# A change to a kernel

A Trainium2 kernel in Tile. Each change is traced through the code before it is run; then its result is given, and at the end why.

## The inputs

From the reference program:

~~~python
D_MODEL = 1024
BATCH = 1
SEQ = 2048
DEPTH = 1
GRID_W = 64
CTX_LEN = 256
D_MIX = D_MODEL
C_CONV = D_MIX // 2
CONV_K = 31
N_HEADS = 8
QK_NOPE = 64
QK_ROPE = 32
V_DIM = 64
Q_LORA = 384
KV_LORA = 256
D_FF = 2816
FFN_K = 3
Q_BLOCK = 128
ROPE_THETA = 10000.0
LN_EPS = 1e-5
ALPHA = (2 * DEPTH) ** 0.25
BETA = (8 * DEPTH) ** -0.25
D_IN = 2 * C_CONV + Q_LORA + KV_LORA + QK_ROPE
SOFTMAX_SCALE = (QK_NOPE + QK_ROPE) ** -0.5
kernel_name = 'hybrid_conformer_mla_convffn_prefix_ctx'
_drawn_inputs = setup_inputs
def setup_inputs(seed: int = 0) -> dict:
    key = jax.random.key(seed)
    ks = jax.random.split(key, 32)
    L = DEPTH
    def nrm(k, shape, s):
        return s * jax.random.normal(k, shape, jnp.float32)
    return {
        'x': nrm(ks[0], (BATCH, SEQ, D_MODEL), 1.0),
        'c': nrm(ks[1], (BATCH, D_MODEL), 1.0),
        'ctx': nrm(ks[2], (BATCH, CTX_LEN, D_MODEL), 1.0),
        'c_ctx': nrm(ks[3], (D_MODEL,), 1.0),
        'w_ada': nrm(ks[4], (L, D_MODEL, 6 * D_MODEL), D_MODEL ** -0.5),
        'b_ada': nrm(ks[5], (L, 6 * D_MODEL), 0.02),
        'w_in': nrm(ks[6], (L, D_MODEL, D_IN), D_MODEL ** -0.5),
        'conv_dw_w': nrm(ks[7], (L, CONV_K, C_CONV), CONV_K ** -0.5),
        'conv_dw_b': nrm(ks[8], (L, C_CONV), 0.02),
        'conv_ln_g': 1.0 + nrm(ks[9], (L, C_CONV), 0.05),
        'conv_ln_b': nrm(ks[10], (L, C_CONV), 0.02),
        'q_norm_g': 1.0 + nrm(ks[11], (L, Q_LORA), 0.05),
        'w_uq': nrm(ks[12], (L, Q_LORA, N_HEADS * (QK_NOPE + QK_ROPE)), Q_LORA ** -0.5),
        'kv_norm_g': 1.0 + nrm(ks[13], (L, KV_LORA), 0.05),
        'w_ukv': nrm(ks[14], (L, KV_LORA, N_HEADS * (QK_NOPE + V_DIM)), KV_LORA ** -0.5),
        'w_o': nrm(ks[15], (L, D_MIX, D_MODEL), BETA * D_MIX ** -0.5),
        'b_o': nrm(ks[16], (L, D_MODEL), 0.02),
        'ln1_g': 1.0 + nrm(ks[17], (L, D_MODEL), 0.05),
        'ln1_b': nrm(ks[18], (L, D_MODEL), 0.02),
        'w_up': nrm(ks[19], (L, D_MODEL, 2 * D_FF), D_MODEL ** -0.5),
        'ffn_dw_w': nrm(ks[20], (L, FFN_K, 2 * D_FF), FFN_K ** -0.5),
        'ffn_dw_b': nrm(ks[21], (L, 2 * D_FF), 0.02),
        'w_down': nrm(ks[22], (L, D_FF, D_MODEL), BETA * D_FF ** -0.5),
        'b_down': nrm(ks[23], (L, D_MODEL), 0.02),
        'ln2_g': 1.0 + nrm(ks[24], (L, D_MODEL), 0.05),
        'ln2_b': nrm(ks[25], (L, D_MODEL), 0.02),
    }
def setup_inputs(seed=0):
    import zlib
    import numpy as np
    out = dict(_drawn_inputs(seed))
    spreads = {}
    factors = {'ctx': 8.0,
     'c_ctx': 3.424,
     'b_ada': 3.515,
     'conv_dw_b': 8.0,
     'conv_ln_g': 7.313,
     'conv_ln_b': 37.085,
     'q_norm_g': 8.0,
     'w_uq': 3.331,
     'kv_norm_g': 8.0,
     'b_o': 5.384,
     'ln1_b': 2.825,
     'ffn_dw_b': 7.625,
     'b_down': 5.432,
     'ln2_b': 2.812}
    for name, (base, spread) in spreads.items():
        noise = np.random.default_rng([zlib.crc32(name.encode()), seed]).standard_normal(out[name].shape)
        drawn = base * np.exp(spread * noise) if base else spread * noise
        out[name] = __import__('jax').numpy.asarray(drawn.astype(out[name].dtype))
    for name, factor in factors.items():
        out[name] = (out[name] * factor).astype(out[name].dtype)
    return out
~~~

## The kernel

This version passes the check below. Parts that the changes do not touch are left out, as marked.

~~~python
import math
from contextlib import ExitStack
import numpy as np
import concourse.bass as bass
import concourse.tile as tile
from concourse import mybir
from concourse.masks import make_identity
from concourse._compat import with_exitstack
F32 = mybir.dt.float32
F32R = mybir.dt.float32r
F16 = mybir.dt.float16
AF = mybir.ActivationFunctionType
# ... lines 13 to 15 left out
DRAM = bass.MemoryType.DRAM
P = 128
D = 1024
KB = D // P
SEQ = 2048
NT = SEQ // P
# ... lines 22 to 29 left out
FF = 2816
NF = FF // P
NFH = NF // 2
EPS = 1e-5
ALPHA = 2.0 ** 0.25
SCALE = 96.0 ** -0.5
SHIFT = 14.0 * math.log(2.0)
HT = SEQ // 2
VH = 272
PC = (("", "", "", "ABC"),) * 4
DRS = ((4, 4, 3, 3), (4, 3, 3, 3), (0, 0, 0, 0))
DRQ = (7, 18)
P2D = (0, 1, 1)
PB = (2, 4, 3)
KN = (1152, 1664, 4)
LFB = 4
WQB = 9
# ... lines 47 to 53 stand in the diff
OPL = 1
WS0 = 2
OPV = (((0, 1, 2), (0, 1, 2)), ((), (0, 1, 2, 3)))
LNC = 9
MAN = ("PE", "Activation")
MANA = "all"
MANW = ("PE", "Activation")
MANU = ("DVE",)
MAND = ("SP", "Activation")
OI = (3, 12)
CTS = 4
CY = 2
W5C = 11
W5D = (2, 2, 2)
W5E = (1, 1, 2)
@with_exitstack
def layer(ctx, tc, t, out):
    nc = tc.nc
    V, S, G, T = nc.vector, nc.scalar, nc.gpsimd, nc.tensor
    dma = nc.sync.dma_start
    adma = nc.scalar.dma_start
    def pool(es, name, bufs=1, space=None, side=None):
# ... lines 76 to 81 left out
    def sub_lo(eng, lo, full, hi):
        eng.tensor_tensor(lo, full, hi.bitcast(F32), op=ALU.subtract)
    def mm3(ps, lh, ll, rh, rl, first, last):
        T.matmul(ps, lhsT=lh, rhs=rh, start=first, stop=False)
        T.matmul(ps, lhsT=lh, rhs=rl, start=False, stop=False)
        T.matmul(ps, lhsT=ll, rhs=rh, start=False, stop=last)
    const = pool(ctx, "const")
    dram = pool(ctx, "dram", space=DRAM)
# ... lines 90 to 92 left out
    G.memset(mhalf, -0.5)
    ones = const.tile([P, P], F32, name="ones")
    G.memset(ones, 1.0)
# ... lines 96 to 104 left out
    stats_m = const.tile([P, NT, 2], F32, name="stats_m")
    rv_c = const.tile([P, 4], F32, name="rv_c")
    sc_c = const.tile([P, 4], F32, name="sc_c")
    G_c = const.tile([P, KB], F32, name="G_c")
    B_c = const.tile([P, KB], F32, name="B_c")
    d_lat = dram.tile([6, P, NKEY], F32, name="d_lat")
    d_q = dram.tile([NH, P, SEQ], F32, name="d_q")
    d_k = dram.tile([4, P, NKEY], F32, name="d_k")
    d_conv = dram.tile([4, P, SEQ], F32, name="d_conv")
    d_h2 = dram.tile([KB, P, SEQ], F32, name="d_h2")
    d_r2 = dram.tile([SEQ, D], F32, name="d_r2")
    d_attn = dram.tile([SEQ, NH, 64], F32, name="d_attn")
    d_vv = dram.tile([NH, P, NKB, 130], F16, name="d_vv")
    d_vec = dram.tile([2, P, D], F32, name="d_vec")
    d_v = dram.tile([4, P, 2, HT], F32, name="d_v")
    d_act = dram.tile([NF, P, SEQ], F32, name="d_act")
    d_b = dram.tile([2, 4, 4, P, 512], F32, name="d_b")
# ... lines 122 to 127 stand in the diff
        G.tensor_tensor(r, r, mhalf[:, 0:n], op=ALU.pow)
        return r
    def bn(pl, src, nchunk, mv):
        st = pl.tile([P, nchunk, 6], F32, tag="bnst", name="bnst", bufs=4)
        w = 512
        for i in range(nchunk):
            V.bn_stats(st[:, i, :], src[:, i * w:(i + 1) * w])
        V.bn_aggr(mv, st)
    e1 = ExitStack()
    ps1 = pool(e1, "ps1", space=PSUM)
    def ptile(name):
        return ps1.tile([P, 512], F32, tag="a", name=name, bufs=8)
    s2 = const.tile([P, KB, 2], F32, name="s2")
    S.activation(s2, c_col, AF.Silu)
    rst = const.tile([P, NT + 2], F32, name="rst")
    conv_es = ExitStack()
# ... lines 144 to 155 left out
    def x_load(n):
        src = t["ctx"][(n - NT) * P:(n - NT + 1) * P, :] if n >= NT else t["x"][n * P:(n + 1) * P, :]
        xts[n] = p1b.tile([P, D], F32, tag="xt", name="xt", bufs=3)
        dma(xts[n], src)
    def x_stats(n):
        bn(p1, xts[n], 2, mvx[:, n, :])
        V.tensor_scalar(rst[:, n:n + 1], mvx[:, n, 1:2], EPS, None, op0=ALU.add)
        G.tensor_tensor(rst[:, n:n + 1], rst[:, n:n + 1], mhalf[:, 0:1], op=ALU.pow)
    def x_norm(n):
        V.tensor_scalar(xts[n], xts[n], mvx[:, n, 0:1], rst[:, n:n + 1], op0=ALU.subtract, op1=ALU.mult)
    tx = {}
    def t_x(n):
        tx[n] = [ptile("xtr"), ptile("xtr")]
        for k in range(KB):
            T.transpose(tx[n][k // 4][:, (k % 4) * P:(k % 4 + 1) * P], xts[n][:, k * P:(k + 1) * P], ident)
    man1 = ExitStack()
    def region(m):
# ... lines 173 to 175 left out
        elif m:
# ... lines 177 to 185 left out
    def split_x(n, hf=None):
        if hf != 1:
            xs[n] = [p1b.tile([P, KB, P], F32R, tag=nm, name=nm, bufs=2) for nm in ("xh", "xl")]
        sl = slice(0, KB) if hf is None else slice(4 * hf, 4 * hf + 4)
        V.tensor_copy(xs[n][0][:, sl], xf[n][:, sl])
        sub_lo(G, xs[n][1][:, sl], xf[n][:, sl], xs[n][0][:, sl])
# ... lines 192 to 197 left out
    def mod_rows(c0, ps):
        pt = ptile("padt")
        mrow = p1.tile([P, 6 * P], F32, tag="z", name="mrow", bufs=2)[0:2, 0:512]
        S.copy(mrow, ps[0:2, :])
        yield
        for i in range(4):
            T.transpose(pt[:, 2 * i:2 * i + 2], mrow[:, i * P:(i + 1) * P], ident[0:2, 0:2])
# ... lines 205 to 209 left out
    dacc = [cvp.tile([P, 772], F32, tag="cyy", name="dacc", bufs=4)[:, 0:512] for _ in range(2)]
    for ci, c0 in enumerate((0, D, 512)):
        ps = ptile("pada")
        for k in range(KB):
            w = t2k("wada")
            dma(w, t["w_ada"][k * P:(k + 1) * P, c0:c0 + 512])
            T.matmul(ps[0:2, :], lhsT=s2[:, k, :], rhs=w, start=(k == 0), stop=(k == KB - 1))
            if mr is not None and k == 1:
                next(mr)
# ... lines 219 to 223 left out
            if k % 3 == 2:
                kd = ci * 2 + k // 3
                if kd < KB:
                    w = cvp.tile([P, 512], F32, tag="chn", name="wadad", bufs=3)
                    dma(w, t["w_ada"][kd * P:(kd + 1) * P, 1536:2048])
                    for m in range(2):
                        if kd == 0:
                            V.tensor_scalar(dacc[m], w, s2[:, kd, m:m + 1], None, op0=ALU.mult)
                        else:
                            V.scalar_tensor_tensor(dacc[m], w, s2[:, kd, m:m + 1], dacc[m], op0=ALU.mult, op1=ALU.add)
        mr = mod_rows(c0, ps)
        next(mr)
# ... lines 236 to 240 left out
    for kd in range(6, KB):
        w = cvp.tile([P, 512], F32, tag="chn", name="wadad", bufs=3)
        dma(w, t["w_ada"][kd * P:(kd + 1) * P, 1536:2048])
        for m in range(2):
            V.scalar_tensor_tensor(dacc[m], w, s2[:, kd, m:m + 1], dacc[m], op0=ALU.mult, op1=ALU.add)
    t_x(order[1])
    pt = ptile("padt")
    for i in range(4):
        for m in range(2):
            T.matmul(pt[:, 2 * i + m:2 * i + m + 1], lhsT=dacc[m][:, i * P:(i + 1) * P], rhs=ones[:, 0:1], start=True, stop=True)
    next(mr)
# ... lines 252 to 255 left out
    win = {nm: ([], []) for nm, *_ in WIN}
    def w_in_ld():
        for nm, c0, w, pl, alt in WIN:
            for hk in range(2):
                rows = slice(hk * 512, (hk + 1) * 512)
                if alt == 0:
# ... lines 262 to 264 left out
                    sv = [sv[:, kk, :] for kk in range(4)]
                else:
                    sv = []
                    for kk in range(4):
                        stg = t2k("stg") if hk == 0 else cvp.tile([P, 772], F32, tag="cyy", name="stg", bufs=4)[:, 0:512]
                        k = hk * 4 + kk
                        dma(stg[:, :w], t["w_in"][k * P:(k + 1) * P, c0:c0 + w])
                        sv.append(stg[:, :w])
                yield
                for kk in range(4):
                    h = pl.tile([P, w], F32R, name=f"w{nm}h{hk * 4 + kk}")
                    l = pl.tile([P, w], F32R, name=f"w{nm}l{hk * 4 + kk}")
                    S.copy(h, sv[kk])
                    sub_lo(V, l, sv[kk], h)
                    win[nm][0].append(h)
                    win[nm][1].append(l)
    bg = []
    def drip(n):
        while n > 0 and bg:
            r = next(bg[0], None)
            if r is None:
                bg.pop(0)
# ... lines 287 to 291 left out
    def ada_ld(j):
        q, hk = divmod(j, 2)
# ... lines 294 to 297 left out
    def ada_bg():
        nxt = ada_ld(0)
        yield 1
        fin = None
        for q in range(8):
            acc = cvp.tile([P, 772], F32, tag="cyy", name="macc", bufs=4)[:, 0:512]
            for hk in range(2):
# ... lines 305 to 307 left out
                for kk in range(4):
                    k = hk * 4 + kk
                    if k == 0:
                        S.activation(acc, w[:, kk, :], AF.Copy, scale=s2[:, k, 0:1])
                    else:
                        V.scalar_tensor_tensor(acc, w[:, kk, :], s2[:, k, 0:1], acc, op0=ALU.mult, op1=ALU.add)
                    yield 1
                    if kk == 3 and fin is not None:
                        next(fin, None)
            fin = ada_fin(q, 2 * D + q * 512, acc)
        for _ in range(2):
            yield 1
            yield 1
            next(fin, None)
# ... lines 322 to 326 left out
    def ada_fin(q, c0, acc):
        i, c = divmod(q, 2)
        pg = ptile("pgb")
        if i in (0, 3):
            T.matmul(pg, lhsT=ones, rhs=acc, start=True, stop=True)
# ... lines 332 to 336 left out
        else:
            for kk in range(4):
                T.matmul(pg[:, kk:kk + 1], lhsT=acc[:, kk * P:(kk + 1) * P], rhs=ones[:, 0:1], start=True, stop=True)
# ... lines 340 to 343 left out
    def vnorm_bg():
# ... lines 345 to 347 left out
        for _ in range(4):
# ... lines 349 to 352 left out
        for _ in range(4):
            yield 1
        for j in range(4):
            for k in range(2):
                T.matmul(pn[:, j:j + 1], lhsT=w[:, k, j * P:(j + 1) * P], rhs=ones[:, 0:1], start=(k == 0), stop=(k == 1))
        yield 1
        V.tensor_scalar(sc_c, pn[:, 0:4], 2.0 ** -20, 1e-30, op0=ALU.mult, op1=ALU.max)
        G.tensor_tensor(sc_c, sc_c, mhalf[:, 0:4], op=ALU.pow)
# ... lines 361 to 367 left out
        for j in range(4):
            dg = w[:, j // 2, (j % 2) * P:(j % 2 + 1) * P]
            T.matmul(pb[:, j * P:(j + 1) * P], lhsT=ones, rhs=dg, start=True, stop=True)
        yield 1
        S.copy(vsc, pb)
# ... lines 373 to 375 left out
    def conv_load(g, cvp):
        v = cvp.tile([P, 4, 2, VH], F32, tag="v", name="v", bufs=2)
        lo = g * 256 - 8
        hi = lo + VH
        a, b = max(lo, 0), min(hi, HT)
        if a > lo:
            G.memset(v[:, :, :, 0:a - lo], 0.0)
        if b < hi:
            G.memset(v[:, :, :, VH - (hi - b):], 0.0)
        for e in range(2):
            dma(v[:, :, e, a - lo:b - lo], d_v[:, :, e, a:b].rearrange("j p n -> p j n"))
        return v
    def conv_tap(cvp, onp, acc, src, wt, n, bias=None):
        if n == 0:
            if onp:
                S.activation(acc, src, AF.Identity, scale=wt, bias=0.0 if bias is None else bias)
            elif bias is None:
                V.tensor_scalar(acc, src, wt, None, op0=ALU.mult)
            else:
                V.tensor_scalar(acc, src, wt, bias, op0=ALU.mult, op1=ALU.add)
        elif onp:
            tm = cvp.tile([P, 258], F32, tag="cts", name="cts", bufs=CTS)[:, 0:acc.shape[-1]]
            S.activation(tm, src, AF.Copy, scale=wt)
            G.tensor_tensor(acc, acc, tm, op=ALU.add)
        else:
            V.scalar_tensor_tensor(acc, src, wt, acc, op0=ALU.mult, op1=ALU.add)
    def conv_bg(groups, cvp, ptile, pc):
        vn = None
        for g in groups:
# ... lines 405 to 411 left out
            cy = [cvp.tile([P, 772], F32, tag="cyy", name="cyy", bufs=4) for _ in range(4)]
# ... lines 413 to 424 left out
            for st_ in range(3):
                for j in range(4):
                    onp = "C" in pc[g][j]
                    if st_ == 0 and onp:
                        G.tensor_tensor(ys[j][:, 1, 0:256], ys[j][:, 0, 1:257], bs[j], op=ALU.add)
                    elif st_ == 0:
                        V.scalar_tensor_tensor(ys[j][:, 1, 0:256], ys[j][:, 0, 1:257], conv2b[:, 1, j:j + 1], bs[j],
                                               op0=ALU.add, op1=ALU.add)
                    elif st_ == 1:
                        (G if onp else V).tensor_tensor(v[:, j, 0, 1:], v[:, j, 0, 1:], v[:, j, 1, 1:], op=ALU.add)
                    else:
                        (G if onp else V).tensor_tensor(ys[j][:, 0, 0:256], ys[j][:, 0, 0:256], bs[j], op=ALU.add)
                yield 1
            for k in range(16):
                for j in range(4):
                    onp = "C" in pc[g][j]
                    acc, src, wt = ys[j][:, 1, 0:256], v[:, j, 0, k + 1:k + 257], convs[:, j, k:k + 1]
# ... lines 442 to 483 left out
        ps = ptile(name)
# ... lines 485 to 497 left out
    def z_rope(n):
# ... lines 499 to 502 left out
        if n < NT:
            tmp = p1.tile([P, 4, 16], F32, tag="rt", name="rt", bufs=2)
            cs, sn = rot[:, n, 0, :], rot[:, n, 1, :]
# ... lines 506 to 527 left out
        o = p1.tile([P, 6, P], F32, tag="lo", name="lo", bufs=1)
# ... lines 529 to 550 left out
    for _ in range(3):
# ... lines 552 to 581 left out
    def w2_alloc():
        for nm, kk, w in (("k", 2, 512), ("v", 2, 512), ("q", 3, NH * P)):
            wkv[nm] = [p3w.tile([P, kk, w], F32R, name=f"w{nm}{hl}") for hl in "hl"]
    def wk_prep():
        wkh, wkl = wkv["k"]
        for kk in range(2):
# ... lines 588 to 610 left out
    for q in range(NTT):
# ... lines 612 to 620 left out
        if q == NTT - 1:
            for nm, src in (("k", "w_uk"), ("v", "w_uv")):
                raw[nm] = p1b.tile([P, D], F32, tag="xt", name="raw", bufs=3).rearrange("p (k n) -> p k n", k=2)
# ... lines 624 to 694 left out
    def k_load(kst, h, rope, cs, dma=dma):
# ... lines 696 to 702 left out
    def v_load(h, dma=dma):
# ... lines 704 to 706 left out
    def q_load(h, q4, dma=dma):
# ... lines 708 to 722 left out
        sub_lo(V if nsp in LSV else G, l[:, :W], f[:, :W], h[:, :W])
# ... lines 724 to 730 left out
    def slot(fn=None):
# ... lines 732 to 781 left out
    for kind, g in stages:
        off, W = span(g)
        ntile = W // P
        if kind == "kv":
# ... lines 786 to 804 left out
            for i in range(ntile):
# ... lines 806 to 809 left out
                def fin_v(i=i, pv=pv, vst=vst, off=off, ntile=ntile):
                    pvv = pv.rearrange("p (h d) -> p h d", h=NH)
                    S.copy(vst[:, :, i, 0:64], pvv)
                    V.tensor_tensor(vst[:, :, i, 65:129], pvv, vst[:, :, i, 0:64], op=ALU.subtract)
                    if i == ntile - 1:
                        pre.append(lambda: dma(d_vv[:, :, off // P:off // P + ntile, :].rearrange("h p n d -> p h (n d)"),
# ... lines 816 to 819 left out
        else:
            while nsp < nuse + 3:
                ahead()
            cq = [lats.pop((g, k)) for k in range(3)]
            if g == 3:
                for a in range(KC):
                    pre.append(lambda a=a: k_load(kst0, 0, False, k_cols(a)))
                    if a >= 1:
                        pre.append(lambda a=a: k_split(kst0, 0, k_half(0, False), k_cols(a - 1)))
            for h in range(NH):
# ... lines 830 to 832 left out
                def fin_q(h=h, pq=pq, g=g):
                    o = nqo.pop() if nqo else qo_t()
# ... lines 835 to 845 left out
                if g == 3 and pre:
                    pre.pop(0)()
# ... lines 848 to 854 left out
    while pre:
        pre.pop(0)()
# ... lines 857 to 875 left out
    at = pool(e4, "at", side="left")
# ... lines 877 to 881 left out
    def scores(u):
        h, qt = divmod(u, NT)
        e = h % 2
        qh, ql = qs_[u // 4]
        qs = slice((qt % 4) * P, (qt % 4 + 1) * P)
        mx = at.tile([P, NC_ + 2], F32, tag="mx", name="mx", bufs=3)
        sl = []
        for a, (c0, w) in enumerate(CHS):
            ps = pss.tile([P, 512], F32, tag="s", name="s", bufs=7)
            for n, (lq, ks) in enumerate(((qh, kth[e]), (qh, ktl[e]), (ql, kth[e]))):
                T.matmul(ps[:, :w], lhsT=lq[:, qs], rhs=ks[:, c0:c0 + w], start=(n == 0), stop=(n == 2))
            sl.append(ps[:, :w])
# ... lines 894 to 897 left out
    def exps(sl, mx):
        ph = at.tile([P, 2, NKEY], F16, tag="ph", name="ph", bufs=PB[1])
        p32 = at.tile([P, NKEY], F32, tag="p32", name="p32", bufs=PB[0])
        for a, (c0, w) in enumerate(CHS):
            S.activation(p32[:, c0:c0 + w], sl[a], AF.Exp, scale=SCALE, bias=mx[:, NC_ + 1:NC_ + 2])
        return ph, p32
    def his(ph, p32):
        S.copy(ph[:, 0, :HA], p32[:, :HA])
    def splits(ph, p32):
        V.tensor_copy(ph[:, 0, HA:], p32[:, HA:])
        V.tensor_tensor(ph[:, 1, LP:], p32[:, LP:], ph[:, 0, LP:], op=ALU.subtract)
        G.tensor_tensor(ph[:, 1, :LP], p32[:, :LP], ph[:, 0, :LP], op=ALU.subtract)
# ... lines 910 to 913 left out
    def values(u, pt):
        h, qt = divmod(u, NT)
        vh = vs_[h]
        po = o2[:, u % 2, :]
        for kb in range(NKB):
            T.matmul(po[:, 0:129], lhsT=pt[:, kb, :], rhs=vh[:, kb, 0:129], start=(kb == 0), stop=False)
            T.matmul(po[:, 0:65], lhsT=pt[:, NKB + kb, :], rhs=vh[:, kb, 0:65], start=False, stop=(kb == NKB - 1))
        return po
    def evac(u, po):
        if u % 4 == 0:
            obs[u // 4] = at1.tile([P, 4, 130], F32, tag="ob", name="ob", bufs=2)
        S.copy(obs[u // 4][:, u % 4, 0:129], po[:, 0:129])
    oh7 = wpa.tile([P, NT, 128], F32, name="oh7")
    def combine(u):
        h, qt = divmod(u, NT)
        ob = obs.pop(u // 4)
# ... lines 930 to 932 left out
        elif (u - 3) % (2 * NT) == 0:
# ... lines 934 to 937 left out
        G.tensor_tensor(ob[:, :, 0:64], ob[:, :, 0:64], ob[:, :, 65:129], op=ALU.add)
        G.tensor_tensor(oh[:, qt - 3:qt + 1, (h % 2) * 64:(h % 2 + 1) * 64], ob[:, :, 0:64], ri.to_broadcast([P, 4, 64]), op=ALU.mult)
# ... lines 940 to 947 left out
    def wo_split(k, c, pl, eng):
        w = wst.pop((k, c)) if k < 4 else wraw[k][:, c * 512:(c + 1) * 512]
        sl = slice(c * 512, (c + 1) * 512)
# ... lines 951 to 957 left out
        S.copy(woh[k][:, sl], w)
        sub_lo(eng, wol[k][:, sl], w, woh[k][:, sl])
    def conv_split(cf, ch, cl, eng):
        S.copy(ch, cf)
        sub_lo(eng, cl, cf, ch)
    ys = {}
    def y_conv(tt, ch, cl):
        ys[tt] = [psw.tile([P, 512], F32, tag="s", name="y", bufs=7) for _ in range(2)]
        for c in range(2):
            sl = slice(c * 512, (c + 1) * 512)
            for k in range(4):
                mm3(ys[tt][c], ch[:, k, :], cl[:, k, :], woh[k][:, sl], wol[k][:, sl], k == 0, False)
    def y_attn(tt, ah, al):
        for c in range(2):
            sl = slice(c * 512, (c + 1) * 512)
# ... lines 973 to 982 left out
    for u in range(NU + LAG + 1):
        h, qt = divmod(u, NT)
        if u < NU:
            if h + 1 < NH and qt == 1:
                kstn = k_tile()
                k_load(kstn, h + 1, False, slice(0, NKEY), adma)
                if h == 0:
                    k_load(kstn, 1, True, slice(0, NKEY), adma)
            if qt % 4 == 0 and u + 4 < NU:
                ql_ = q_load(*divmod(u // 4 + 1, 4), adma)
# ... lines 993 to 1010 left out
        if u - 1 in ex:
            pts[u - 1] = splits(*ex.pop(u - 1))
# ... lines 1013 to 1019 left out
        if u - NU in YC:
            tt = YC.index(u - NU)
            y_conv(tt, *early[tt])
        if w in pts:
            po = values(w, pts.pop(w))
        if w >= 1 and w % 4 == 0:
            combine(w - 1)
        if u < NU:
            ph, p32 = exps(*st.pop(u))
# ... lines 1029 to 1032 left out
            if h + 1 < NH and 3 <= qt < 3 + KC:
                k_split(kstn, h + 1, slice(0, P) if h == 0 else k_half(h + 1, False), k_cols(qt - 3))
            if qt % 4 == 1 and u + 4 < NU:
                qs_[u // 4 + 1] = q_split(ql_)
            if WU <= u < WU + 32 and u % 4 == 2:
                wo_split((u - WU) // 8, (u - WU) // 4 % 2, wpa, G)
            if u in (NU - 5, NU - 3, NU - 1):
# ... lines 1040 to 1047 left out
                conv_split(early[tt], eh, el, G)
                early[tt] = (eh, el)
        elif w < NU:
            evac(w, po)
            wo_split(4 + u - NU, 0, wpb, V)
            wo_split(4 + u - NU, 1, wpb, G)
# ... lines 1054 to 1068 left out
    def w5_x(tt):
        S.activation(xr[tt], xr[tt], AF.Identity, scale=stats_m[:, tt, 0:1], bias=stats_m[:, tt, 1:2])
        G.tensor_tensor(xr[tt], xr[tt], g1b, op=ALU.add)
    def w5_conv(tt):
        h = wpb.tile([P, 4, P], F32R, tag="ch", name="ch", bufs=2)
        l = wpb.tile([P, 4, P], F32R, tag="cl", name="cl", bufs=2)
        conv_split(cfs.pop(tt), h, l, G)
        chs[tt] = (h, l)
    def w5_atr(tt):
        p = pso.tile([P, 2, 256], F32, tag="o", name="otr", bufs=1)
        p = [p[:, c, :] for c in range(2)]
        for j in range(4):
            T.transpose(p[j // 2][:, (j % 2) * P:(j % 2 + 1) * P], ats[tt][:, j * P:(j + 1) * P] if j < 3 else oh7[:, tt, :], ident)
        return p
    def w5_at(tt, p):
        h = wpb.tile([P, 4, P], F32R, tag="ah", name="ah", bufs=2)
        l = wpb.tile([P, 4, P], F32R, tag="al", name="al", bufs=2)
        for c in range(2):
            pv = p[c].rearrange("p (j n) -> p j n", j=2)
            S.copy(h[:, 2 * c:2 * c + 2, :], pv)
            V.tensor_tensor(l[:, 2 * c:2 * c + 2, :], pv, h[:, 2 * c:2 * c + 2, :].bitcast(F32), op=ALU.subtract)
        ach[tt] = (h, l)
    def w5_res(tt):
# ... lines 1092 to 1094 left out
        for c in range(2):
            sl = slice(c * 512, (c + 1) * 512)
# ... lines 1097 to 1099 left out
        ys.pop(tt)
# ... lines 1101 to 1104 left out
    def w5_norm(tt):
        x = xr[tt]
        r, nb = nrm.pop(tt)
        S.activation(x, x, AF.Identity, scale=r, bias=nb)
        dma(d_r2[tt * P:(tt + 1) * P, :], x)
    def w5_htr(tt):
        ps = []
        for hf in range(2):
            p = psw.tile([P, 512], F32, tag="s", name="htr", bufs=7)
            for j in range(4):
                k = hf * 4 + j
                T.transpose(p[:, j * P:(j + 1) * P], xr[tt][:, k * P:(k + 1) * P], ident)
            ps.append(p)
        return ps
    def w5_h2(tt, ps):
        h2 = wpb.tile([P, KB, P], F32, tag="h2" if tt < NT - 1 else "x", name="h2", bufs=1 if tt < NT - 1 else 3)
        for k in range(KB):
            S.activation(h2[:, k, :], ps[k // 4][:, (k % 4) * P:(k % 4 + 1) * P], AF.Identity, scale=G_c[:, k:k + 1], bias=B_c[:, k:k + 1])
        dma(d_h2[:, :, tt * P:(tt + 1) * P].rearrange("k p n -> p k n"), h2)
# ... lines 1124 to 1130 stand in the diff
    def h_tile(i, nm):
        pl = fr if i < 2 else fh
        return (pl.tile([P, 4, HC], F32R, tag=f"hh{i}", name=nm + "h", bufs=1),
                pl.tile([P, 4, HC], F32R, tag=f"hl{i}", name=nm + "l", bufs=1))
    TOP = ("t2", "t3", "t1", "t4")
    def h_ld(half, kb, nb, kk):
        f = f_tile("fb")
        r0 = half * HT + nb * HC
        dma(f, d_h2[kb * 4 + kk, :, r0:r0 + HC])
        return f
    def put(half, o, kk, src, eng):
        hh, hl = hop[half, o]
        S.copy(hh[:, kk, :], src)
        sub_lo(eng, hl[:, kk, :], src, hh[:, kk, :])
    def t_bg(half, direct):
        for o in direct:
            hop[half, o] = h_tile(OPS.index(o), "o")
        for kk in range(4):
            b12, b22, b11, b21 = (h_ld(half, kb, nb, kk) for kb, nb in ((0, 1), (1, 1), (0, 0), (1, 0)))
            yield 1
            V.tensor_tensor(b22, b22, b12, op=ALU.subtract)
# ... lines 1152 to 1160 stand in the diff
                if TOP[n] not in direct:
                    dma(d_b[half, n, kk], f)
            yield 1
    def op_ld(half, o):
        fs = []
        for kk in range(4):
            if o in TOP:
                fs.append(f_tile("fb"))
                dma(fs[kk], d_b[half, TOP.index(o), kk])
            else:
                fs.append(h_ld(half, int(o[1]) - 1, int(o[2]) - 1, kk))
        return fs
    def op_put(half, o, fs):
        hop[half, o] = h_tile(OPS.index(o), "o")
# ... lines 1175 to 1189 stand in the diff
            V.tensor_tensor(r["s1"], r["a21"], r["a22"], op=ALU.add)
        elif j == 1:
            r["s2"] = w_tile("s2")
            V.tensor_tensor(r["s2"], r["s1"], r["a11"], op=ALU.subtract)
        elif j == 2:
            r["s3"] = w_tile("s3")
            V.tensor_tensor(r["s3"], r["a11"], r["a21"], op=ALU.subtract)
        elif j == 3:
            r["s4"] = w_tile("s4")
            V.tensor_tensor(r["s4"], r["a12"], r["s2"], op=ALU.subtract)
    def w_split(r, j):
        w = r[WOP[j]]
        h = fr.tile([P, 4, P], F32R, tag="wuh", name="wuh", bufs=RNG)
        l = fr.tile([P, 4, P], F32R, tag="wul", name="wul", bufs=RNG)
# ... lines 1204 to 1215 stand in the diff
        return fx.tile([P, HC], F32, tag=nm, name=nm, bufs=1)
    CW = (HT - 1, HT + 1)
    CO = (0, HT - 1)
    def conv_edge(half, blk, c):
        if half == 0:
            S.copy(cs[:, blk, :], c[:, HT:HT + 2])
        else:
            S.copy(c[:, 0:2], cs[:, blk, :])
    def conv3(half, blk, c, y):
        n, o = CW[half], 2 if half == 0 else 1
        S.activation(y[:, :n], c[:, o:o + n], AF.Identity, scale=fw[:, blk, 1:2], bias=fb[:, blk:blk + 1])
        a = 1 if half == 0 else 0
        V.scalar_tensor_tensor(y[:, a:n], c[:, o - 1 + a:o - 1 + n], fw[:, blk, 0:1], y[:, a:n], op0=ALU.mult, op1=ALU.add)
        z = n if half == 0 else n - 1
# ... lines 1230 to 1243 stand in the diff
        ps = psw.tile([P, 512], F32, tag="s", name="pr", bufs=7)
        prod(j, 0, wsp.pop((0, j)), ps)
        return ps
    bg.append(conv_bg((3,), c3p, lambda nm: psw.tile([P, 512], F32, tag="s", name=nm, bufs=7), PC))
    w5_ld(0)
    bos = [wpb.tile([P, 512], F32, tag="cf", name="bo", bufs=2) for _ in range(2)]
    for c in range(2):
        dma(bos[c], t["b_o"][c * 512:(c + 1) * 512].partition_broadcast(P))
    w5_ldx(0)
    w5_ld(1)
    for c in range(2):
        G.tensor_tensor(g1b[:, c * 512:(c + 1) * 512], g1b[:, c * 512:(c + 1) * 512], bos[c], op=ALU.mult)
    w5_at(0, w5_atr(0))
    w5_x(0)
    nc_ = 3
    for tt in range(NT + 1):
# ... lines 1260 to 1265 left out
        if tt == W5C + 1:
            bg.append(first_prep())
# ... lines 1268 to 1274 left out
        if 3 <= tt < NT:
            y_conv(tt, *chs.pop(tt))
# ... lines 1277 to 1280 left out
        if tt == NT:
            flush()
            p0 = prod_s(0)
            fe = [f_tile("fe") for _ in range(2)]
        if tt >= 1:
            w5_norm(tt - 1)
        if tt == NT:
            S.copy(fe[0], p0)
# ... lines 1289 to 1293 left out
        if tt < NT:
            y_attn(tt, *ach.pop(tt))
# ... lines 1296 to 1300 left out
        if tt == NT:
            p1 = prod_s(1)
            for j in range(WS0, RNG):
                wsp[0, j] = w_split(raws[0], j)
        if tt >= 1:
            w5_h2(tt - 1, hp_)
        if tt == NT:
            V.tensor_tensor(fe[1], p1, fe[0], op=ALU.add)
# ... lines 1309 to 1319 left out
    fx = pool(e7, "fx", side="left")
    cs = fx.tile([P, 2 * NF, 2], F32, name="cs")
    prs = [(half, f) for half in range(2) for f in range(NF)]
    NGR = 3
    NTH = NT // 2
    NGT = NPR * NTH * NGR
    gran = {}
    DWO = ("b11", "b21", "t2", "t3", "t1", "b22", "t4")
    def nblk(g):
        return min(4, NFH - g * 4)
    def g_ld(i):
        u, g = divmod(i, NGR)
        pr, tt = divmod(u, NTH)
        a = w_tile("act")
        k0, nb, t0 = g * 4, nblk(g), tt * P
        if pr < 2 or pr == 6:
            src = d_act[(pr > 0) * NFH + k0:(pr > 0) * NFH + k0 + nb, :, (pr == 6) * HT + t0:(pr == 6) * HT + t0 + P]
        else:
            src = d_s[(1, 2, 0, 3)[pr - 2], k0:k0 + nb, :, t0:t0 + P]
        dma(a[:, 0:nb, :], src.rearrange("f p n -> p f n"))
        gran[i] = a
    def g_split(i):
        nb = nblk(i % NGR)
        a = gran.pop(i)
        h = fr.tile([P, 4, P], F32R, tag="wuh", name="ah", bufs=RNG)
        l = fr.tile([P, 4, P], F32R, tag="wul", name="al", bufs=RNG)
        S.copy(h[:, 0:nb, :], a[:, 0:nb, :])
        sub_lo(G if i % 3 == 2 else V, l[:, 0:nb, :], a[:, 0:nb, :], h[:, 0:nb, :])
        gran[i] = (h, l)
    wdt, wdr = {}, {}
    def wd_ld(pr, g):
        wdr[pr, g] = []
        for f in range(g * 4, g * 4 + nblk(g)):
            w = f_tile("wd")[:, 0:512]
            dma(w, d_t[pr, f])
            wdr[pr, g].append(w)
    def wd_prep(pr, g):
        hh, hl = h_tile((pr * 3 + g) % 6, "wd")
        for kk, w in enumerate(wdr.pop((pr, g))):
            S.copy(hh[:, kk, :512], w)
            sub_lo(G if kk % 2 else V, hl[:, kk, :512], w, hh[:, kk, :512])
        wdt[pr, g] = (hh, hl)
    g2r = fx.tile([P, D], F32, name="g2r")
    def tw_bg():
        dma(g2r, d_vec[1])
        for f in range(NFH):
            b = {}
            for nm, kb, nb in (("b11", 0, 0), ("b12", 0, 1), ("b21", 1, 0), ("b22", 1, 1)):
                b[nm] = f_tile("tw")[:, 0:512]
                r0 = (kb * NFH + f) * P
                dma(b[nm], t["w_down"][r0:r0 + P, nb * 512:(nb + 1) * 512])
            yield 1
            for n, nm in enumerate(b):
                c = int(nm[2] == "2")
                V.tensor_tensor(b[nm], b[nm], g2r[:, c * 512:(c + 1) * 512], op=ALU.mult)
                if n % 2:
                    yield 1
            for nm in ("b11", "b21", "b22"):
                dma(d_t[DWO.index(nm), f], b[nm])
            yield 1
            for n, (o, x, y) in enumerate((("b11", "b12", "b11"), ("b12", "b22", "b12"), ("b22", "b22", "b11"), ("b21", "b22", "b21"))):
                V.tensor_tensor(b[o], b[x], b[y], op=ALU.subtract)
                if n % 2:
                    yield 1
# ... lines 1384 to 1431 stand in the diff
        ca = fx.tile([P, 2 + HT], F32, tag="ca", name="ca", bufs=1)
# ... lines 1433 to 1467 stand in the diff
                    wd_ld(0, j + 1)
# ... lines 1469 to 1510 stand in the diff
    e8 = ExitStack()
    fd = pool(e8, "fd", side="left")
    et = [fd.tile([P, 512], F32, name=f"et{i}") for i in range(NTH)]
    u3 = [fd.tile([P, 512], F32, name=f"u3{i}") for i in range(NTH)]
    std = fd.tile([P, NT, 2, 6], F32, name="std")
    rh = fh.tile([P, 4 * HC], F32, tag="hh6", name="rh", bufs=1)
    rl = fh.tile([P, 4 * HC], F32, tag="hl6", name="rl", bufs=1)
    ag, ab, l2g, l2b = rh[:, 0:D], rh[:, D:2 * D], rl[:, 0:D], rl[:, D:2 * D]
    def d_rows():
        dma(ag, t["ln1_g_row"].partition_broadcast(P))
        dma(ab, t["ln1_b_row"].partition_broadcast(P))
        V.tensor_scalar(ag, ag, ALPHA, None, op0=ALU.mult)
        yield
        for c in range(2):
            cs = slice(c * 512, (c + 1) * 512)
            bd, g2 = f_tile("bd")[:, 0:512], f_tile("g2")[:, 0:512]
            dma(bd, t["b_down"][cs].partition_broadcast(P))
            dma(g2, d_vec[1, :, cs])
            G.tensor_tensor(bd, bd, g2, op=ALU.mult)
            V.scalar_tensor_tensor(ab[:, cs], ab[:, cs], ALPHA, bd, op0=ALU.mult, op1=ALU.add)
# ... lines 1531 to 1534 left out
    def res_ld(row, c):
# ... lines 1536 to 1538 left out
        G.tensor_tensor(r, r, ab[:, c * 512:(c + 1) * 512], op=ALU.add)
# ... lines 1540 to 1544 left out
    def d_ln(row, h0, h1, late):
# ... lines 1546 to 1550 left out
        for c, h in ((0, h0), (1, h1)):
            cs = slice(c * 512, (c + 1) * 512)
            S.activation(h, h, AF.Identity, scale=r, bias=nb)
            V.tensor_tensor(h, h, l2g[:, cs], op=ALU.mult)
            (V if late or c else G).tensor_tensor(h, h, l2b[:, cs], op=ALU.add)
            dma(out[row * P:(row + 1) * P, cs], h)
    def d_pre(pr, tt):
        if pr == 1:
            pre_[pr, tt] = res_ld(tt, 0)
        elif pr == 4:
            pre_[pr, tt] = (res_ld(NTH + tt, 1), res_ld(tt, 1))
        elif pr == 5:
            pre_[pr, tt] = (y_ld(tt), res_ld(NTH + tt, 0))
        elif pr == 6:
            pre_[pr, tt] = y_ld(NTH + tt)
    def d_fin(pr, tt, ps):
        x = pre_.pop((pr, tt), None)
        if pr == 0:
            S.copy(et[tt], ps)
        elif pr == 1:
# ... lines 1571 to 1574 left out
        elif pr == 2:
            V.tensor_tensor(et[tt], ps, et[tt], op=ALU.add)
        elif pr == 3:
            V.tensor_tensor(u3[tt], ps, et[tt], op=ALU.add)
        elif pr == 4:
            row = NTH + tt
            V.tensor_tensor(x[0], x[0], u3[tt], op=ALU.add)
# ... lines 1582 to 1586 left out
        elif pr == 5:
# ... lines 1588 to 1590 left out
            V.tensor_tensor(u3[tt], u3[tt], x[1], op=ALU.add)
        else:
            row = NTH + tt
            V.tensor_tensor(u3[tt], u3[tt], ps, op=ALU.subtract)
            V.bn_stats(std[:, row, 0, :], u3[tt])
            d_ln(row, u3[tt], x, tt == NTH - 1)
    dr_ = d_rows()
    pend = None
    for u in range(NPR * NTH):
        pr, tt = divmod(u, NTH)
        ps = cps("down")
        for g in range(NGR):
            i = u * NGR + g
            nb = nblk(g)
            ah, al = gran.pop(i)
            hh, hl = wdt[pr, g]
            for kk in range(nb):
                mm3(ps, ah[:, kk, :], al[:, kk, :], hh[:, kk, :512], hl[:, kk, :512], g == 0 and kk == 0, g == NGR - 1 and kk == nb - 1)
            if i + RNG < NGT:
                g_split(i + RNG)
            if i + GLA < NGT:
                g_ld(i + GLA)
# ... lines 1613 to 1615 left out
            if g == 2:
                if u + 1 < NPR * NTH:
                    d_pre(*divmod(u + 1, NTH))
                if pr == 0 and tt in (1, 3):
                    next(dr_)
                if pr + 1 < NPR and tt in (0, 2, 4):
                    wd_ld(pr + 1, tt // 2)
                if pr + 1 < NPR and tt in (1, 3, 5):
# ... lines 1624 to 1630 left out
def _cols(a, n):
    return np.ascontiguousarray(np.reshape(a, (n, P)).T)
def _tables():
# ... lines 1634 to 1638 left out
    cs, sn = np.cos(ang), np.sin(ang)
    rot = np.stack([cs, sn], axis=1).reshape(NT, P, 2, 16).transpose(1, 0, 2, 3)
    one = np.ones((64, SEQ), np.float32)
    rope = np.concatenate([cs.T, cs.T, sn.T, sn.T], axis=0)
    qtab = np.stack([np.concatenate([one, rope]), np.concatenate([rope, one])])
    return np.ascontiguousarray(rot, dtype=np.float32), np.ascontiguousarray(qtab, dtype=np.float32)
def arrays_of(inputs):
# ... lines 1646 to 1674 left out
    a["w_up"] = f["w_up"][0].reshape(KB, P, 2 * NF, P).transpose(2, 1, 0, 3)
    a["ffn_w"] = f["ffn_dw_w"][0].reshape(3, 2 * NF, P).transpose(2, 1, 0)
    a["ffn_b"] = _cols(f["ffn_dw_b"], 2 * NF)
# ... lines 1678 to 1695 left out
~~~

## The check

Each version is built for the chip and then run in the instruction-level simulator with its race detector on. The run must end, and the outputs must be finite and agree with the reference within bounds. A version can fail by a data race, a semaphore race, a deadlock, NaN or inf, wrong values, a read of memory that it has not written, or a refusal by the build. The simulator fills memory that was never written with NaN and refuses most reads of bytes that still belong to an earlier tile. Tile gives a tile its slot at its first write; tiles of one tag take their slots in the order in which the code first writes them, while other ready work may be reordered; a deadlock over slots is found when the kernel is built.

## Change 1, to the kernel above

~~~diff
--- before.py
+++ after.py
@@ -47,7 +47,9 @@
 RNG = 6
 FRB = 6
 GLA = 10
-TWS = (0, 0, 1, 0, 1, 1, 2)
+TWS = (0, 1, 0, 1, 1, 0, 2)
+FSL = (0, 2, 4, 5)
+SSL = (1, 2, 4, 5)
 WVV = (0, 1)
 LSV = (0, 1)
 YC = (0, 2, 4)
@@ -122,6 +124,7 @@
     d_res = dram.tile([SEQ, 512], F32, name="d_res")
     d_s = dram.tile([4, NFH, P, HT], F32, name="d_s")
     d_t = dram.tile([7, NFH, P, 512], F32, name="d_t")
+    d_ws = dram.tile([NF, 4, P, 4, P], F32, name="d_ws")
     def rstd_of(pl, var_ap, n=1):
         r = pl.tile([P, n], F32, tag="rstd", name="rstd", bufs=6)
         V.tensor_scalar(r, var_ap, EPS, None, op0=ALU.add)
@@ -1124,7 +1127,7 @@
         xr.pop(tt)
     HC = HT // 2
     NPR = 7
-    OPS = ("b11", "t2", "b21", "t3", "t1", "t4", "b22")
+    OPS = ("b11", "b21", "t2", "t1", "t3", "b22", "t4")
     hop = {}
     def f_tile(nm):
         return fr.tile([P, HC], F32, tag="f", name=nm, bufs=FRB)
@@ -1152,9 +1155,9 @@
             V.tensor_tensor(b12, b12, b11, op=ALU.subtract)
             if "b11" in direct:
                 put(half, "b11", kk, b11, G)
+            if "b21" in direct:
+                put(half, "b21", kk, b21, V)
             V.tensor_tensor(b11, b22, b11, op=ALU.add)
-            if "t2" in direct:
-                put(half, "t2", kk, b11, V)
             V.tensor_tensor(b21, b21, b11, op=ALU.subtract)
             yield 1
             for n, f in enumerate((b11, b22, b12, b21)):
@@ -1175,15 +1178,23 @@
         for kk in range(4):
             put(half, o, kk, fs[kk], (V if kk in OPV[half][o in TOP] else G))
     raws, wsp = {}, {}
-    WOP = ("a11", "s2", "a12", "s3", "s1", "a22", "s4")
+    WOP = ("a11", "a12", "s2", "s1", "s3", "s4", "a22")
     def w_tile(nm):
         return fr.tile([P, 4, P], F32, tag="wq", name=nm, bufs=WQB)
-    def w_ld(f):
+    RAW = {"a11": (0, 0), "a21": (1, 0), "a22": (1, 1), "a12": (0, 1)}
+    SUM = ("s1", "s2", "s3", "s4")
+    def w_ld(f, nms=("a11", "a21", "a12", "a22")):
         r = {}
-        for nm, blk, kb in (("a11", f, 0), ("a21", NF + f, 0), ("a22", NF + f, 1), ("a12", f, 1)):
+        for nm in nms:
             r[nm] = w_tile(nm)
-            dma(r[nm], t["w_up"][blk, :, kb * 4:kb * 4 + 4, :])
+            if nm in RAW:
+                blk, kb = RAW[nm]
+                dma(r[nm], t["w_up"][blk * NF + f, :, kb * 4:kb * 4 + 4, :])
+            else:
+                dma(r[nm], d_ws[f, SUM.index(nm)])
         return r
+    def s_put(f, r, j):
+        dma(d_ws[f, j], r[SUM[j]])
     def w_sum(r, j):
         if j == 0:
             r["s1"] = w_tile("s1")
@@ -1204,12 +1215,13 @@
         S.copy(h, w)
         sub_lo(G, l, w, h)
         return h, l
-    def prod(j, half, wp_, ps):
+    def prod(j, half, wp_, ps, fresh=True):
         wh, wl = wp_
         hh, hl = hop[half, OPS[j]]
         for k in range(4):
             for n, (lw, rx) in enumerate(((wh, hh), (wh, hl), (wl, hh))):
-                T.matmul(ps, lhsT=lw[:, k, :], rhs=rx[:, k, :], start=(k == 0 and n == 0), stop=(k == 3 and n == 2))
+                T.matmul(ps, lhsT=lw[:, k, :], rhs=rx[:, k, :], start=(fresh and k == 0 and n == 0), stop=(k == 3 and n == 2),
+                         skip_group_check=not fresh)
     def cps(nm):
         return ps6.tile([P, HC], F32, tag="c", name=nm, bufs=8)
     def eu(nm):
@@ -1230,14 +1242,15 @@
         V.scalar_tensor_tensor(y[:, :z], c[:, o + 1:o + 1 + z], fw[:, blk, 2:3], y[:, :z], op0=ALU.mult, op1=ALU.add)
     def first_prep():
         raws[0] = w_ld(0)
-        for _ in t_bg(0, ("b11", "t2")):
+        for _ in t_bg(0, ("b11", "b21")):
             yield 1
         for j in range(4):
             w_sum(raws[0], j)
+            s_put(0, raws[0], j)
         for j in range(WS0):
             wsp[0, j] = w_split(raws[0], j)
             yield 1
-        pre_b.append(op_ld(0, "b21"))
+        pre_b.append(op_ld(0, OPS[2]))
         yield 1
     pre_b = []
     def prod_s(j):
@@ -1384,48 +1397,82 @@
             for nm, src in (("t1", "b11"), ("t3", "b12"), ("t2", "b22"), ("t4", "b21")):
                 dma(d_t[DWO.index(nm), f], b[src])
             yield 1
-    def s_bg(f, ya):
+    def s_ld(f):
         b = []
         lo = f < NFH
         for c in range(2):
-            cs = slice(c * 512, (c + 1) * 512)
-            cb = slice(HT + c * 512, HT + (c + 1) * 512)
+            cs_ = slice(c * 512, (c + 1) * 512)
+            cb_ = slice(HT + c * 512, HT + (c + 1) * 512)
             b.append([])
-            for src in (() if lo else (d_act[f - NFH, :, cb], d_act[f - NFH, :, cs])):
+            for src in (() if lo else (d_act[f - NFH, :, cb_], d_act[f - NFH, :, cs_])):
                 b[c].append(f_tile("sa"))
                 dma(b[c][-1], src)
             w = 512 - c
             b[c].append(f_tile("sa"))
             dma(b[c][-1][:, :w], d_act[f, :, c * 512:c * 512 + w])
-            if c:
-                S.copy(b[c][-1][:, w:], ya[:, 0:1])
-        yield
-        for c in range(2):
-            x = b[c]
-            y = ya[:, 1 + c * 512:1 + (c + 1) * 512]
-            if lo:
-                G.tensor_tensor(x[0], x[0], y, op=ALU.subtract)
-            else:
-                V.tensor_tensor(x[0], x[0], y, op=ALU.add)
-                V.tensor_tensor(x[1], x[0], x[1], op=ALU.subtract)
-                V.tensor_tensor(x[2], x[2], x[1], op=ALU.subtract)
-            yield
-        for c in range(2):
-            cs = slice(c * 512, (c + 1) * 512)
-            for k, x in zip((2,) if lo else (0, 1, 3), b[c]):
-                dma(d_s[k, f % NFH, :, cs], x)
-        yield
+        return b
+    def s_sum(f, ya, b, c):
+        x = b[c]
+        y = ya[:, 1 + c * 512:1 + (c + 1) * 512]
+        if c:
+            S.copy(x[-1][:, 511:512], ya[:, 0:1])
+        if f < NFH:
+            G.tensor_tensor(x[0], x[0], y, op=ALU.subtract)
+        else:
+            V.tensor_tensor(x[0], x[0], y, op=ALU.add)
+            V.tensor_tensor(x[1], x[0], x[1], op=ALU.subtract)
+            V.tensor_tensor(x[2], x[2], x[1], op=ALU.subtract)
+    def s_st(f, b, c):
+        for k, x in zip((2,) if f < NFH else (0, 1, 3), b[c]):
+            dma(d_s[k, f % NFH, :, c * 512:(c + 1) * 512], x)
     LU = len(prs) * NPR
-    op_put(0, "b21", pre_b[0])
-    tail = []
+    op_put(0, OPS[2], pre_b[0])
+    sched = {}
+    def at_slot(i, fn):
+        sched.setdefault(i, []).append(fn)
+    def slot_ld(m):
+        if m >= LU:
+            g_ld(m - LU)
+        elif m >= NF * NPR:
+            p, j = divmod(m, NPR)
+            raws.setdefault(p, {}).update(w_ld(prs[p][1], (WOP[j],)))
+    def fin(p, half, f, ca, cb):
+        yt = {}
+        n = CW[half]
+        i0 = (p + 1) * NPR
+        def f0():
+            yt["b"] = fx.tile([P, HT + 1], F32, tag="yb", name="yb", bufs=1)
+            conv_edge(half, NF + f, cb)
+            conv3(half, NF + f, cb, yt["b"])
+        def f1():
+            yt["a"] = fx.tile([P, HT + 1], F32, tag="ya", name="ya", bufs=2)
+            conv_edge(half, f, ca)
+            conv3(half, f, ca, yt["a"])
+        def f2():
+            S.activation(yt["a"][:, :n], yt["a"][:, :n], AF.Silu)
+        def f3():
+            y = yt["a"][:, :n]
+            V.tensor_tensor(y, y, yt["b"][:, :n], op=ALU.mult)
+            dma(d_act[f, :, CO[half]:CO[half] + n], y)
+        def f4():
+            yt["s"] = s_ld(f)
+        for k, fn in zip(FSL, (f0, f1, f2, f3)):
+            at_slot(i0 + k, fn)
+        if half == 1:
+            at_slot(i0 + 3, f4)
+            for c in range(2):
+                at_slot(i0 + 6 + c, lambda c=c: s_sum(f, yt["a"], yt["s"], c))
+                at_slot(i0 + 8 + c, lambda c=c: s_st(f, yt["s"], c))
     for p, (half, f) in enumerate(prs):
         last = p + 1 == len(prs)
-        if not last:
+        if p + 1 < NF:
             raws[p + 1] = w_ld(prs[p + 1][1])
-        else:
+            for k, i in enumerate(SSL):
+                i = p * NPR + max(i, 2 if p == 0 else 0)
+                at_slot(i, lambda p=p, k=k: w_sum(raws[p + 1], k))
+                at_slot(i + 2, lambda p=p, k=k: s_put(p + 1, raws[p + 1], k))
+        if last:
             wd_ld(0, 0)
-            for i in range(3):
-                g_ld(i)
         if p == 1:
             twg = tw_bg()
             tbg = t_bg(1, ())
@@ -1433,35 +1480,45 @@
         cb = fx.tile([P, 2 + HT], F32, tag="cb", name="cb", bufs=1)
         (ca0, ca1), (cb0, cb1) = ((c[:, 2:2 + HC], c[:, 2 + HC:]) for c in (ca, cb))
         e1t, u2, u3, u4 = eu("e1"), eu("u2"), eu("u3"), eu("u4")
-        adds = ((None, None), (u2, e1t), (ca0, e1t), (u3, u2), (cb1, u3), (cb0, u3), (ca1, u4))
-        todo_ = tail
-        tail = []
         if p == 0:
-            for x, y in zip((e1t, u2), fe):
-                S.copy(x, y)
-            op_put(0, "t3", op_ld(0, "t3"))
+            S.copy(e1t, fe[0])
+            S.copy(ca0, fe[1])
+            op_put(0, OPS[3], op_ld(0, OPS[3]))
         for j in range(2 if p == 0 else 0, NPR):
-            ps = cps("prod")
-            prod(j, half, wsp.pop((p, j)), ps)
-            if j == 0:
-                S.copy(e1t, ps)
+            i = p * NPR + j
+            if j == (2 if p == 0 else 0):
+                px = cps("px")
+                prod(j, half, wsp.pop((p, j)), px)
+            elif j % 2 == 0:
+                prod(j, half, wsp.pop((p, j)), px, False)
             else:
-                V.tensor_tensor(adds[j][0], ps, adds[j][1], op=ALU.add)
-            if j == 4:
-                V.tensor_tensor(u4, ps, u2, op=ALU.add)
-            if todo_:
-                todo_.pop(0)()
-            if not last and j < 4:
-                for k in range(0 if p == 0 and j == 2 else j, j + 1):
-                    w_sum(raws[p + 1], k)
-            i = p * NPR + j + RNG
+                pz = cps("prod")
+                prod(j, half, wsp.pop((p, j)), pz)
+            if j % 2 == 0:
+                to = (e1t, u2, u3, cb0)[j // 2]
+                if p == 0:
+                    V.tensor_tensor(to, px, e1t, op=ALU.add)
+                else:
+                    S.copy(to, px)
+            if j == 1:
+                V.tensor_tensor(ca0, pz, e1t, op=ALU.add)
+            elif j == 3:
+                V.tensor_tensor(u4, pz, u2, op=ALU.add)
+                p3_ = pz
+            elif j == 4:
+                V.tensor_tensor(cb1, p3_, u3, op=ALU.add)
+            elif j == 5:
+                V.tensor_tensor(ca1, pz, u4, op=ALU.add)
             if p == 0 and j == 2:
                 wsp[0, 6] = w_split(raws[0], 6)
                 wsp[1, 0] = w_split(raws[1], 0)
-            if i < LU:
-                wsp[divmod(i, NPR)] = w_split(raws[i // NPR], i % NPR)
+            for fn in sched.pop(i, ()):
+                fn()
+            if i + RNG < LU:
+                q, k = divmod(i + RNG, NPR)
+                wsp[q, k] = w_split(raws[q], k)
             else:
-                g_split(i - LU)
+                g_split(i + RNG - LU)
             if last and j < 3:
                 wd_prep(0, j)
                 if j < 2:
@@ -1469,42 +1526,17 @@
             for _ in range(TWS[j] if 1 <= p < NF - 1 else 0):
                 if next(twg, None) is None:
                     next(tbg, None)
-            if last:
-                g_ld(j + 3)
+            slot_ld(i + GLA)
             if p == 0 and 2 <= j < 5:
                 op_put(0, OPS[j + 2], op_ld(0, OPS[j + 2]))
             if p in (NF - 1, NF) and 0 <= (p - NF + 1) * NPR + j - OPL < NPR:
                 o = OPS[(p - NF + 1) * NPR + j - OPL]
                 op_put(1, o, op_ld(1, o))
         raws.pop(p)
-        def fin(half=half, f=f, ca=ca, cb=cb):
-            yt = {}
-            def f0():
-                yt["b"] = fx.tile([P, HT + 1], F32, tag="yb", name="yb", bufs=1)
-                conv_edge(half, NF + f, cb)
-                conv3(half, NF + f, cb, yt["b"])
-            def f1():
-                yt["a"] = fx.tile([P, HT + 1], F32, tag="ya", name="ya", bufs=2)
-                conv_edge(half, f, ca)
-                conv3(half, f, ca, yt["a"])
-            def f2():
-                y = yt["a"][:, :CW[half]]
-                S.activation(y, y, AF.Silu)
-            def f3():
-                n = CW[half]
-                y = yt["a"][:, :n]
-                V.tensor_tensor(y, y, yt["b"][:, :n], op=ALU.mult)
-                dma(d_act[f, :, CO[half]:CO[half] + n], y)
-                if half == 1:
-                    yt["s"] = s_bg(f, yt["a"])
-                    next(yt["s"])
-            def f4():
-                if half == 1:
-                    next(yt["s"], None)
-            return [f0, f1, f2, f3, f4, f4, f4]
-        tail = fin()
-    for fn in tail:
-        fn()
+        fin(p, half, f, ca, cb)
+    for i in sorted(sched):
+        for fn in sched[i]:
+            fn()
     e7.close()
     if MAND != MANU:
         region(MAND)
~~~

### Trace

1. The hunks, in order.
- Constants: `TWS` reordered; new slot offsets `FSL`, `SSL`.
- New DRAM tile `d_ws` [22, 4, P, 4, P].
- `OPS` reordered; it fixes tags `hh{i}`/`hl{i}` (bufs=1).
- `t_bg`: direct put of "b21" replaces "t2" (tag `f`).
- `WOP` reordered; `w_ld` takes names and can read `d_ws`; new `s_put` (tag `wq`, 9 slots).
- `prod`: `fresh` sets `start`; `skip_group_check`.
- `first_prep`: `s_put(0, …)`, preload of `OPS[2]`.
- `s_bg` split into `s_ld`, `s_sum`, `s_st` (tag `f`, 6 slots); `sched`, `slot_ld`, `fin`.
- Loop head: `w_ld` only for p+1 < 22; `w_sum` and `s_put` scheduled.
- Loop body: PSUM tiles `px`, `pz` (tag `c`, 8 slots); `px` accumulates over j = 0, 2, 4, 6.
- Tail: `slot_ld(i + GLA)`, leftover `sched` entries.

2. Algebra. The pairs are P0=a11·b11, P1=a12·b21, P2=s2·t2, P3=s1·t1, P4=s3·t3, P5=s4·b22, P6=a22·t4, the same pairs as before. For p>0: e1t=P0, ca0=P1+P0, u2=P0+P2, u4=P3+u2, u3=u2+P4, cb1=P3+u3, ca1=P5+u4, cb0=u3+P6. All equal the old sums. For p=0, `px` starts at j=2, and adding `e1t` gives P0+P2, P0+P2+P4, P0+P2+P4+P6. `fe[1]` = p1+fe[0] is now ca0 and is copied there. No value moves.

3. Accumulation into `px`. Is a `start=False` matmul after a read of `px` sound? The Trainium skill, PSUM page, states that engine accesses leave the written-bits alone and that a synchronised read in mid-group is allowed; it warns that a second `first_mm` in the same bank clears the bits. `px` and `pz` are separate live [P, 512] fp32 tiles, one bank each. A pair takes four tiles of 8; `p3_` lives until j=4. The suspicion closes on the separate banks.

4. `t_bg`. `put(half, "b21", kk, b21, V)` is traced before `b21` is overwritten by `b21 - b11`, and "b11" is put before its overwrite. With "t2" not direct, `d_b[0, 0]` is stored, and `op_ld(0, "t2")` follows the end of `t_bg`. In the loop, t1 is put at the head, t3, b22, t4 at j=2, 3, 4, each before its product.

5. Half-1 operands. Index (p−21)·7+j−1 gives OPS[0..5] at p=21, j=1..6 and OPS[6] at p=22, j=0. Each replaces a tile whose last product, j−1, is already traced. `tbg` steps: 20 pairs × sum(TWS)=5 give 100, as with the old tuple (sum 5).

6. `w_sum` against `w_split`, p ≥ 1. Slot j splits (p,6) at j=0, then (p+1, j−1). Sums run before the split in a slot: s1 at j=1, s2 at 2, s3 at 4, s4 at 5. Splits need s2 at j=3, s1 at 4, s3 at 5, s4 at 6. At p=0, s1 and s2 both come at j=2 and (1,2)=s2 is split at j=2 after `sched`. Every key exists in time.

7. `wq` slots, half 0. At the head of p ≥ 1, a22 of p is alive, and s4 of p waits for its `s_put` at j=5+2, which is slot 0 of p. Four loads make 6; a22 and s4 go at j=0 without needing a new `wq` slot. Sums bring the count to at most 8. At p=0 the head holds a22 of pair 0 plus four loads, then s1, s2: 7 beyond tiles whose splits are already traced. Those splits need `wuh` slots: (0,0)..(0,5) fill 6; `prod_s` frees two for (0,6), (1,0); `prod(2)` frees one for (1,1). Nothing exceeds 9.

8. `d_ws` order. `slot_ld(m)` at i=m−10 starts at m=154. Pair 22 reads `d_ws[0]`, written in `first_prep`. The last write, `s_put(21, …, 3)`, is at i=147; `d_ws[21]` is read from m=303. Split of m is at i=m−6, four slots after its load, so about five `wq` tiles live. `raws.setdefault(22)` is made at i=144 and popped only after p=22. `d_ws` is a pool tile, so its write precedes its read under tracking.

9. `g_ld`. LU=308; i=298..307 loads granules 0..9, the same ten as before, though granules 0..2 now start at p=42, j=4. They read `d_act[0..10, :, 0:256]`, written in half 0. `g_split(0..5)` runs at i=302..307, each after its load. Granules 6..9 stay in `wq`: four tiles.

10. `fin` timing. f0 (i0+0) reads `cb` before the next `cb1` write at j=4; f1 (i0+2) reads `ca`, but the next pair writes its `ca0` at j=1. Tag `ca` has bufs=1. The line `V.tensor_tensor(ca0, pz, e1t, op=ALU.add)` of pair p+1, j=1, is the first write of the new tile and needs the slot of the old one. The old tile is released after all its accessors: `conv_edge` and `conv3` of f1, traced at j=2.

11. Is that a cycle or only a reordering? In the passing code `ca0` was written at j=2 and f1 ran at j=1; the change swaps the two. f1 for pair p needs: old `ca` complete (ca1 at j=5 of p), `cs`, `fw`, `fb`, and a `ya` slot. In half 0, `ya` (bufs=2) of p−1 and p−2 are freed by f3, traced earlier. f1 depends on nothing that follows the new `ca0` write. Tile gives the slot at the first write and may reorder other ready work, so f1's ScalarE and VectorE instructions could be placed ahead of the stalled add if the scheduler is free.

12. Is it free here? The constants read `MANU = ("DVE",)` and the tail has `if MAND != MANU: region(MAND)`, so this loop appears to run under `region(MANU)`. The body of `region` is left out, and what it fixes for VectorE cannot be read. If VectorE keeps traced order, the add at j=1 waits for the release of old `ca`, which needs the two `V.scalar_tensor_tensor` of `conv3` queued behind it. The Trainium skill, PSUM page, states that the VectorE queue is strict FIFO, so that order is a cycle, first at p=1.

13. Correction check on slot numbers. `fin(0)` has i0=7; `FSL` puts f0 at 7, f1 at 9, f2 at 11, f3 at 12. Pair 1, j=1 is i=8, before 9. The inversion stands for every pair from 1 to 43.

14. Half-1 tail, briefly. f4 sits at i0+3, f3 at i0+5. `s_ld(f)` loads `d_act[f, :, 0:1023]` and rows f−11, all older; f3 writes from column 1023. For f ≥ 11 it takes six `f` tiles, all 6 slots. Their `s_st` is at i0+8, i0+9; the next `s_ld` is at i0+10, after both. At p=43, `wd_ld` tiles meet these: `s_st(41, c)` at j=1, 2 of p=43 frees them without needing `wd`, provided the DMA queue is not held in traced order. `ya` of p is last read at i0+7, before f1 of p+2.

15. Weighing. Values, PSUM bits and DRAM order close. The printed lines show a bufs=1 tile first written on VectorE ahead of VectorE reads of its predecessor, and printed constants name VectorE as the engine singled out in this phase. The forecast is a slot deadlock found at build, at the `ca0` add of pair 1; a pass needs the scheduler to hoist f1 over that add.

Verdict before the run: it deadlocks (chance of passing: 30 in 100).

### Result

The version deadlocked.

~~~text
DeadlockException: Deadlock detected!
Tile ca_18947 (needed by I-18990, InstTensorTensor from kernel.py::1504) is waiting for a slot of tag 'ca' (without tag= or offset=, a tile's tag is its name) of pool 'fx' (bufs=1); all of that tag's slots are held by ca_18751.
Tile tw_19253 (needed by I-19254, InstDMACopy from kernel.py::1383) is waiting for a slot of tag 'f' of pool 'fr' (bufs=6); all of that tag's slots are held by tw_18998, tw_19000, tw_19002, tw_19004, tw_19249, tw_19251.
Tile e1_19130 (needed by I-19147, InstTensorCopy from kernel.py::1502) is waiting for a slot of tag 'e1' (without tag= or offset=, a tile's tag is its name) of pool 'fx' (bufs=1); all of that tag's slots are held by e1_18949.
If the tiles on a line above must be live at the same time, raise bufs= for their tag or give some of them another tag.
  line 1724, in kernel: with tile.TileContext(nc) as tc:
~~~

## Trying a fix

Steps 10 to 13 found this: `ca_18947`, wanted by I-18990 (line 1504), is pair 1's, `ca_18751` pair 0's. The `tw_` and `e1_` waits follow from the stalled add. Since `sched` runs after slot 1's add, `f1` needs offset 0; `ca` stays at `bufs=1`.

~~~diff
--- before.py
+++ after.py
@@ -49,5 +49,5 @@
 GLA = 10
 TWS = (0, 1, 0, 1, 1, 0, 2)
-FSL = (0, 2, 4, 5)
+FSL = (0, 0, 4, 5)
 SSL = (1, 2, 4, 5)
 WVV = (0, 1)
~~~

Both convolutions of a finished pair are now traced at slot 0, before the next `ca0` add, so `ca` needs one slot. `ya` still has two: its tile from two pairs back was last read a pair earlier. No space is added. The risk is a hidden fault at pair 43, where `wd_ld` wants `f` slots before `s_st(41, c)` is traced; likely the DMA queue is free to reorder there. Chance of passing: 80 in 100.

The patched version passed the check.

The pass confirms that the slot-0 trace of `f1` closes the deadlock and that pair 43's `f` slots suffice; the patched version was not run on a chip. The forecast's free DMA queue was a guess at the left-out body of `region`, but the pass bears it out at pair 43: the six `f` slots are held by the tiles of `s_ld(41 - NF)`, and the `wd` loads that want them are traced before the stores of `s_st` that free them, all through `nc.sync`. Had that queue been held to traced order there, the build would have deadlocked. The patch cures the fault. It gives up the two-slot spacing of `f0` and `f1`. `bufs=2` on `ca` would be another place, if `fx` has the space.

## Why change 1 failed

The first half of the rule comes from the check's text: a tile takes its slot at its first write. The other half is step 10's: a `bufs=1` slot is free only after the old tile's last access, here a read. If the engine of that first write is held to traced order, the reader's instructions on that engine have to be traced before it. That VectorE is so held here likely comes from `MANU = ("DVE",)`. Before the change `f1` ran at j=1 and `ca0` was first written at j=2.

On a chip. The build stops while the instructions are being ordered, so no program exists and nothing reaches a chip.

The trace in hindsight. Step 10 decided it, and step 13's slots (7, 9, 11, 12 against 8) recount correctly. Step 6 is false in one slot: at p=0, j=2 the split is `divmod(2 + RNG, NPR)` = (1,1), which is a12; (1,2) = s2 is split at j=3, still after its sum. Step 9 is false in its columns: granules 0..9 cover tt = 0..3 and read `d_act[0..10, :, 0:512]`, still written in half 0. Step 5 gives all 100 steps to `tbg`: `twg` takes the first 77 (11 blocks of 7 yields), and `tbg` gets the other 23, more than its 12 yields. None of these slips touches the verdict. Step 12 rested on the left-out `region`; the result settles step 11's doubt: `f1` was not hoisted over the add. Step 14's doubt on tag `f` at p=43 is settled for the check: the patched version keeps f4 at i0+3 and the same `s_st` slots, and passes.

To carry over. When deferred epilogue steps are moved to new slots or products are reordered, take each tag and compare the place of the new tile's first write with the place of the last access to the tile whose slot it needs (with bufs=1 the tile just before it), above all when both run on one engine that may be held to traced order. Within one slot, check also whether the deferred steps are traced before or after the slot's own writes.
